# A change to a kernel

A Trainium2 kernel in raw Bass. Each change is traced through the code before it is run; then its result is given, and at the end why.

## The inputs

From the reference program:

~~~python
D_MODEL = 1024
BATCH = 1
SEQ = 512
DEPTH = 2
DEC_BATCH = 1
DEC_SEQ = 64
PAST_LEN = 512
CHUNK = 64
PLE_DIM = 256
HEAD_DIM = 64
NORM_EPS = 1e-6
NEG_BIG = -1e30
TINY = 1e-30
Q_BLOCK = 128
D_FF = 2816
MLA_HEADS = 6
MLA_Q_LORA = 256
MLA_KV_LORA = 128
MLA_NOPE = 64
MLA_ROPE = 32
MLA_V = 64
ROPE_BASE = 10000.0
SWA_HEADS = 6
SWA_KV_HEADS = 2
SWA_WINDOW = 128
SWA_WIN_CHUNKS = SWA_WINDOW // CHUNK
HG_HEADS = 4
HG_KEY = 64
HG_VAL = 64
MLA_IN = MLA_Q_LORA + MLA_KV_LORA + MLA_ROPE
SWA_IN = (SWA_HEADS + 2 * SWA_KV_HEADS) * HEAD_DIM
HG_IN = HG_HEADS * (2 * HG_KEY + 2 * HG_VAL)
D_IN = MLA_IN + SWA_IN + HG_IN
D_MIX = MLA_HEADS * MLA_V + SWA_HEADS * HEAD_DIM + HG_HEADS * HG_VAL
kernel_name = 'hybrid_mla_swa_hgrn2_streaming_step'
_drawn_inputs = setup_inputs
def setup_inputs(seed: int = 0) -> dict:
    key = jax.random.key(seed)
    ks = jax.random.split(key, 40)
    it = iter([ks[j] for j in range(40)])
    nrm = lambda shape, scale: jax.random.normal(next(it), shape, jnp.float32) * scale
    gain = lambda shape: 1.0 + 0.05 * jax.random.normal(next(it), shape, jnp.float32)
    return {
        'x_prompt': nrm((BATCH, SEQ, D_MODEL), 1.0),
        'x_sample': nrm((DEC_BATCH, DEC_SEQ, D_MODEL), 1.0),
        'p_prompt': nrm((DEPTH, BATCH, SEQ, PLE_DIM), 1.0),
        'p_sample': nrm((DEPTH, DEC_BATCH, DEC_SEQ, PLE_DIM), 1.0),
        'cache_mla_ckv': nrm((DEPTH, DEC_BATCH, PAST_LEN, MLA_KV_LORA), 1.0),
        'cache_mla_krope': nrm((DEPTH, DEC_BATCH, PAST_LEN, MLA_ROPE), 1.0),
        'cache_swa_k': nrm((DEPTH, DEC_BATCH, SWA_WINDOW, SWA_KV_HEADS, HEAD_DIM), 1.0),
        'cache_swa_v': nrm((DEPTH, DEC_BATCH, SWA_WINDOW, SWA_KV_HEADS, HEAD_DIM), 1.0),
        'state_hgrn': nrm((DEPTH, DEC_BATCH, HG_HEADS, HG_KEY, HG_VAL), 0.5),
        'ffn1_norm': gain((DEPTH, D_MODEL)),
        'ffn1_up': nrm((DEPTH, D_MODEL, 2 * D_FF), D_MODEL ** -0.5),
        'ffn1_down': nrm((DEPTH, D_FF, D_MODEL), D_FF ** -0.5),
        'mix_norm': gain((DEPTH, D_MODEL)),
        'w_in': nrm((DEPTH, D_MODEL, D_IN), D_MODEL ** -0.5),
        'mla_q_norm': gain((DEPTH, MLA_Q_LORA)),
        'mla_w_uq': nrm((DEPTH, MLA_Q_LORA, MLA_HEADS * (MLA_NOPE + MLA_ROPE)), MLA_Q_LORA ** -0.5),
        'mla_kv_norm': gain((DEPTH, MLA_KV_LORA)),
        'mla_w_ukv': nrm((DEPTH, MLA_KV_LORA, MLA_HEADS * (MLA_NOPE + MLA_V)), MLA_KV_LORA ** -0.5),
        'swa_sinks': nrm((DEPTH, SWA_HEADS), 0.5),
        'hg_lb_logits': nrm((DEPTH, HG_HEADS * HG_KEY), 0.5),
        'hg_out_norm': gain((DEPTH, HG_VAL)),
        'w_out': nrm((DEPTH, D_MIX, D_MODEL), D_MIX ** -0.5),
        'ffn2_norm': gain((DEPTH, D_MODEL)),
        'ffn2_up': nrm((DEPTH, D_MODEL, 2 * D_FF), D_MODEL ** -0.5),
        'ffn2_down': nrm((DEPTH, D_FF, D_MODEL), D_FF ** -0.5),
        'ple_norm': gain((DEPTH, D_MODEL)),
        'ple_gate': nrm((DEPTH, D_MODEL, D_MODEL), D_MODEL ** -0.5),
        'ple_proj': nrm((DEPTH, PLE_DIM, D_MODEL), PLE_DIM ** -0.5),
        'final_norm': gain((D_MODEL,)),
    }
def setup_inputs(seed=0):
    import zlib
    import numpy as np
    out = dict(_drawn_inputs(seed))
    spreads = {}
    factors = {'mla_q_norm': 8.0, 'swa_sinks': 8.0, 'hg_out_norm': 3.408, 'ple_norm': 4.861}
    for name, (base, spread) in spreads.items():
        noise = np.random.default_rng([zlib.crc32(name.encode()), seed]).standard_normal(out[name].shape)
        drawn = base * np.exp(spread * noise) if base else spread * noise
        out[name] = __import__('jax').numpy.asarray(drawn.astype(out[name].dtype))
    for name, factor in factors.items():
        out[name] = (out[name] * factor).astype(out[name].dtype)
    return out
~~~

## The kernel

This version passes the check below. Parts that the changes do not touch are left out, as marked.

~~~python
from contextlib import ExitStack
import numpy as np
import concourse.bass as bass
from concourse import mybir
F32 = mybir.dt.float32
F32R = mybir.dt.float32r
U8 = mybir.dt.uint8
ALU = mybir.AluOpType
ACT = mybir.ActivationFunctionType
AX = mybir.AxisListType
P = 128
DEPTH, D_MODEL, D_FF = 2, 1024, 2816
PROMPT, SAMPLE, PAST = 512, 64, 512
TOK = PROMPT + SAMPLE
HALF = TOK // 2
KD = D_MODEL // P
EPS, TINY = 1e-6, 1e-30
CHUNK_W = KD * P
FF_GROUPS = (8, 8, 6)
ROPE, NOPE = 32, 64
MLA_SCALE = (NOPE + ROPE) ** -0.5
SWA_SCALE = 64 ** -0.5
NEG = -1e30
FAR = 1e33
W_SLOTS, RAW_SLOTS, AHEAD = 4, 2, 3
# ... lines 26 to 42 left out
PAR = dict(mix=0, ffn2=8, ple=16, next=24, q_norm=32, kv_norm=34, hg_out=35, sink=36)
PAR_W = 42
# ... lines 45 to 54 left out
def plan():
    stored, items, uses, freed, raw = {}, {}, {}, [], {}
# ... lines 57 to 62 left out
        stored[name] = len(stored)
# ... lines 64 to 73 left out
        before = PARTS * PAIR_NO[f, g, q]
# ... lines 75 to 119 left out
DR, CH, US, FREED, RAW, AT_PLACE = plan()
N_DR, N_CH, N_PAIRS = len(DR), len(CH), len(PAIR_NO)
ITEM = {i: name for name, i in CH.items()}
PAD_US = -len(US) % 4
N_US = len(US) + PAD_US
# ... lines 125 to 163 left out
    def __init__(self, ctx, nc, name, per, seed=0):
        self.sem = ctx.enter_context(nc.semaphore(name))
        self.per, self.seed = per, seed
    def at(self, layer, count, more=0):
        return layer * self.per + (count + self.seed) + more
def hybrid_step(nc, x_t, p_t, w_all, uq, ukv, par_d, logits_d, cos_sin, ident_d, ones_d, head_ones_d, comb_d,
# ... lines 170 to 172 left out
    with ctx:
        base = -(-nc.sbuf_base // 64) * 64
        top = [base]
        def place(name, shape, dt=F32, at=None):
            size = int(np.prod(shape[1:])) * (1 if dt == U8 else 4)
            offset = top[0] if at is None else at
            if at is None:
                top[0] += -(-size // 32) * 32
            return nc.alloc_sbuf_tensor_at(name, shape, dt, offset=offset)
        T_BYTES = TOK * 4
        h = place("h", [P, KD, TOK])
        region = [top[0], top[0] + 2 * KD * T_BYTES]
        top[0] += 4 * KD * T_BYTES
        w_hi = place("w_hi", [P, W_SLOTS, CHUNK_W], F32R)
        w_lo = place("w_lo", [P, W_SLOTS, CHUNK_W], F32R)
# ... lines 188 to 190 left out
        par = place("par", [P, PAR_W])
# ... lines 192 to 199 left out
        eps = place("eps", [P, 1])
# ... lines 201 to 222 left out
        gate = place("gate", [P, 2, TOK], at=dense_at)
        val = place("val", [P, 2, TOK], at=dense_at + 2 * T_BYTES)
# ... lines 225 to 230 left out
        S = place("S", [P, 2, N_HG + 2, 64])
# ... lines 232 to 243 left out
        def arena(i):
# ... lines 245 to 257 left out
            m.kr = place(f"kr_{i}", [P, TOK], at=hid_at + T_BYTES)
            m.c_root = place(f"c_root_{i}", [P, TOK], at=hid_at + 2 * T_BYTES)
            m.A = place(f"A_{i}", [P, 2, N_HG, 64], at=hid_at + 3 * T_BYTES)
            m.swvT = place(f"swvT_{i}", [P, TOK], at=hid_at + 5 * T_BYTES)
            m.eG = place(f"eG_{i}", [P, 2, TOK], at=hid_at + 6 * T_BYTES)
            m.lv_q = m.eG
            m.qG = place(f"qG_{i}", [P, 2, TOK], at=hid_lo_at)
            m.fx = place(f"fx_{i}", [P, 2, TOK], at=hid_lo_at + 2 * T_BYTES)
            m.lv_e = place(f"lv_e_{i}", [P, 2, TOK], at=hid_lo_at + 2 * T_BYTES)
            m.vT = place(f"vT_{i}", [P, 2, TOK], at=hid_lo_at + 4 * T_BYTES)
            m.kdT = place(f"kdT_{i}", [P, 2, N_HG, 64], at=hid_lo_at + 4 * T_BYTES)
            m.kd = place(f"kd_{i}", [P, 2, TOK], at=hid_lo_at + 6 * T_BYTES)
# ... lines 270 to 272 left out
            def over(name, shape):
                t = place(name, shape, at=off[0])
                off[0] += -(-int(np.prod(shape[1:])) * 4 // 32) * 32
                assert off[0] <= xg_at + 2 * KD * T_BYTES
                return t
            m.kT = over(f"kT_{i}", [P, 2, PROMPT + PAST + SAMPLE])
            m.qT = over(f"qT_{i}", [P, 2, TOK])
            m.prob = over(f"prob_{i}", [P, 2, 2, 512])
            m.probT = over(f"probT_{i}", [P, 2, 2, 512])
            m.scaled_id = over(f"scaled_id_{i}", [P, 2, 2, P])
            m.stat = over(f"stat_{i}", [P, 2, 8])
# ... lines 284 to 292 stand in the diff
            return 2 * (u % (2 if beside_hgrn(u) else 4))
        def beside_hgrn(u):
            return US["ckv"] <= u <= US["swq2"]
        def hg_bank(name):
            return 6 - 2 * (STEPS.index(name) % 2)
        def hg_flat(name):
# ... lines 299 to 309 left out
        def ev(name, per, seed=0):
            return Event(ctx, nc, name, per, seed)
# ... lines 312 to 321 left out
        made = ev("made", N_US, 8)
# ... lines 323 to 332 left out
        inverted = ev("inverted", 4)
        passed = ev("passed", 0)
        const_in = ev("const_in", 0)
        gain_in = ev("gain_in", 0)
        x_in = [ev(f"x_in{t}", 0) for t in range(KD)]
        x_sq = ev("x_sq", 0)
# ... lines 339 to 344 stand in the diff
        last_sq = ev("last_sq", 0)
        last_sum = ev("last_sum", 0)
        last_root = ev("last_root", 0)
        last_inv = ev("last_inv", 0)
        lb_step = ev("lb_step", 0)
        lb_exp = ev("lb_exp", 0)
# ... lines 351 to 405 left out
        h_emb = ev("h_emb", 8)
        y_done = ev("y_done", 0)
        token_half = (slice(0, HALF), slice(HALF, TOK))
        stored = ev("stored", 16 * 10)
# ... lines 410 to 472 left out
        def _(sp):
            m = arenas[0]
            def load(layer, name, wait=True):
                place, no = RAW[name]
                if no > 1 or layer:
                    sp.wait_ge(wlo_ready.sem, wlo_ready.at(layer - (no == 1), BEFORE[name] + 1))
                sp.dma_start(raw_home(name), w_all[layer * N_DR + DR[name]]).then_inc(raw_in[place].sem, 16)
            load(0, ORDER[0])
            for t in range(1, KD, 2):
                sp.dma_start(h[:, t, :], x_t[:, t, :]).then_inc(x_in[t].sem, 16)
            load(0, ORDER[1])
            for dst, src in ((ones[:, :], ones_d), (cs[:, :], cos_sin), (ident[:, :], ident_d),
                             (head_ones[:, :], head_ones_d), (comb[:, :, :], comb_d), (dist[:, :], dist_d),
                             (diag[:, :], diag_d), (lbl[:, :, :], logits_d)):
                sp.dma_start(dst, src).then_inc(const_in.sem, 16)
            for L, m in enumerate(arenas):
                inputs = DR["ffn1.2.up6"]
                for name in ORDER[0 if L else RAW_SLOTS:inputs]:
                    if name == "ffn1.0.down2":
                        sp.wait_ge(made.sem, made.at(L, US["ffn1.0.up8"] + 1))
                    load(L, name)
                sp.wait_ge(made.sem, made.at(L, US["ffn1.2.up0"] + 1))
                if L == 0:
                    sp.dma_start(mask_f[:, :, :], mask_d).then_inc(mask_in.sem, 16)
                sp.dma_start(par[:, :], par_d[L]).then_inc(layer_in.sem, 16)
                sp.dma_start(uq_w[:, :, :, :], uq[L]).then_inc(layer_in.sem, 16)
                sp.dma_start(ckv[:, PROMPT:PROMPT + PAST], ckv_c[L]).then_inc(layer_in.sem, 16)
                sp.dma_start(swk[:, PROMPT:PROMPT + 128], swk_c[L]).then_inc(layer_in.sem, 16)
                sp.dma_start(swv[:, 4, :], swv_c[L]).then_inc(layer_in.sem, 16)
                sp.dma_start(S[:, :, S_SAMPLE, :], hg_s[L]).then_inc(layer_in.sem, 16)
# ... lines 503 to 505 left out
                sp.wait_ge(made.sem, made.at(L, US["swq2"] + 1))
                for a in range(2):
                    sp.dma_start(m.kT[64:96, a, PROMPT:PROMPT + PAST], krope_c[L]).then_inc(late_in.sem, 16)
                sp.dma_start(m.kT[96:100, :, :], late_k_d).then_inc(late_in.sem, 16)
                sp.dma_start(m.qT[96:100, :, :], late_q_d).then_inc(late_in.sem, 16)
                sp.dma_start(m.ukv_w[:, :, :], ukv[L]).then_inc(late_in.sem, 16)
                sp.wait_ge(c_norm.sem, c_norm.at(L, 5))
                sp.dma_start(ckv_o[L, :, 0:PROMPT], ckv[:, 0:PROMPT]).then_inc(stored.sem, 16)
                sp.dma_start(ckv_o[L, :, PROMPT:TOK], ckv[:, PROMPT + PAST:]).then_inc(stored.sem, 16)
                sp.dma_start(krope_o[L], krs[64:96, :]).then_inc(stored.sem, 16)
                sp.wait_ge(drained.sem, drained.at(L, US["swq2"] + 1))
                sp.dma_start(swk_o[L, 0], swk[:, PROMPT - 128:PROMPT]).then_inc(stored.sem, 16)
                sp.dma_start(swk_o[L, 1], swk[:, PROMPT + 64:]).then_inc(stored.sem, 16)
                sp.dma_start(swv_o[L, 0], swv[:, 3, :]).then_inc(stored.sem, 16)
                sp.dma_start(swv_o[L, 1, 0:64], swv[64:128, 4, :]).then_inc(stored.sem, 16)
                sp.dma_start(swv_o[L, 1, 64:128], swv[0:64, 5, :]).then_inc(stored.sem, 16)
                sp.wait_ge(S_ready.sem, S_ready.at(L, S_ready.per))
                sp.dma_start(hg_o[L, 0], S[:, :, N_HG - 2, :]).then_inc(stored.sem, 16)
                sp.dma_start(hg_o[L, 1], S[:, :, S_SAMPLE + 1, :]).then_inc(stored.sem, 16)
                sp.wait_ge(stored.sem, stored.at(L, stored.per))
                by_itself(sp)
                for name in ORDER[n_mix:]:
                    if name == "ffn2.2.up6":
# ... lines 529 to 539 stand in the diff
            act.dma_start(par[:, :], par_d[DEPTH]).then_inc(gain_in.sem, 16)
            for t in range(0, KD, 2):
                act.dma_start(h[:, t, :], x_t[:, t, :]).then_inc(x_in[t].sem, 16)
            act.wait_ge(zeroed.sem, 1)
            act.activation(first_use[:, :], zero[:, 0:1], ACT.Copy)
            def split_hi(layer, n):
                s, name = n % W_SLOTS, ITEM[n]
# ... lines 547 to 556 left out
                if n >= W_SLOTS or layer:
                    signal, count = FREED[(n - W_SLOTS) % N_CH]
                    signal = made if signal == "made" else part_made
                    act.wait_ge(signal.sem, signal.at(layer - (n < W_SLOTS), count))
                if at is None:
                    act.activation(w_hi[:, s, :], raw_home(name), ACT.Copy).then_inc(whi_ready.sem, 1)
                else:
                    count = len(ITEM_PARTS[i])
                    act.activation(item_slot(w_hi, n, count), item_raw(q, i), ACT.Copy).then_inc(whi_ready.sem, 1)
# ... lines 566 to 570 left out
            def root(layer, use, scale, out, k):
                act.wait_ge(made.sem, made.at(layer, US[use] + 1))
# ... lines 573 to 585 left out
            for t in range(KD):
                act.activation(sq8[:, t, :], h[:, t, :], ACT.Square).then_inc(x_sq.sem, 1)
# ... lines 588 to 590 left out
            def ffn(L, f):
                for g, pairs in enumerate(FF_GROUPS):
# ... lines 593 to 601 left out
                    for t in range(pairs):
# ... lines 603 to 615 left out
                        if not split:
                            act.activation(m.hid_hi[:, t, :], val[:, b, :], ACT.Copy).then_inc(hidhi_ready.sem, 1)
# ... lines 618 to 623 left out
                        if f == "ffn2" and g == 2 and t == 3:
                            act.wait_ge(p_in.sem, p_in.at(L, 16))
                            act.activation(p_hi[:, :, :], p_raw[:, :, :], ACT.Copy).then_inc(p_split.sem, 1)
# ... lines 627 to 634 left out
                    for t in range(KD):
                        step(L, CH[f"{f}.{g}.down{t}"])
                        act.wait_ge(drained.sem, drained.at(L, US[f"{f}.{g}.down{t}"] + 1))
                        if f == "ffn1" and t == 0:
                            act.wait_ge(layer_in.sem, layer_in.at(L, layer_in.per))
                        xg_split(t, PAR["mix"] if f == "ffn1" else PAR["ple"], m)
            def mixer_inputs(L):
                for name in W_IN:
# ... lines 643 to 645 left out
                    if name == "q0":
                        act.wait_ge(drained.sem, drained.at(L, US["f1"] + 1))
                        act.activation(m.fx[:, :, :], m.fx[:, :, :], ACT.Exp, scale=-1.0).then_inc(f_exp.sem, 1)
# ... lines 649 to 653 left out
                    if name == "i1":
                        act.wait_ge(G_ready.sem, G_ready.at(L, G_ready.per))
# ... lines 656 to 716 left out
            def softmax_exp(L, u):
# ... lines 718 to 723 left out
                for a in range(1 if v == 4 else 2):
                    if kind == "swa":
                        ins = act.activation(m.prob[:, b, a, 0:nk + 1], score[:, b, a, 0:nk + 1], ACT.Exp,
                                             bias=m.stat[:, b, 2 + a:3 + a], scale=SWA_SCALE,
# ... lines 728 to 730 left out
                    elif v < 4:
                        act.activation(m.prob[:, b, a, 0:nk], s_pair(x)[:, a, 0:nk], ACT.Exp,
                                       bias=m.stat[:, b, 2 + a:3 + a], scale=MLA_SCALE,
                                       accum_out=m.stat[:, b, 4 + a:5 + a]).then_inc(s_free[x % 2].sem, 1)
                    else:
                        act.activation(flat[:, 0:nk], s_flat(x)[:, 0:nk], ACT.Exp, bias=m.stat[:, b, 2:3],
                                       scale=MLA_SCALE, accum_out=m.stat[:, b, 4:5]).then_inc(s_free[x % 2].sem, 2)
# ... lines 738 to 749 left out
            def outputs(L, pair, part):
                cols = out_cols[part]
                act.wait_ge(pv_done.sem, pv_done.at(L, VARIANTS * pair + 4 + part))
                act.activation(m.out_raw[:, out_tile(pair), cols], out_flat[:, cols], ACT.Copy).then_inc(out_copied.sem, 1)
# ... lines 754 to 756 left out
            def attention(L):
# ... lines 758 to 762 left out
                for u in range(UNITS):
                    if u + 1 < UNITS:
                        copy_t(L, u + 1)
                    if u == MEAN_SQUARES:
                        for j in range(2):
                            x = X["M", j]
                            made_wait(act, L, x)
                            act.activation(halves(m.tmp[:, j, :]), s_pair(x)[:, :, 0:HALF], ACT.Sqrt,
                                           bias=eps[:, 0:1]).then_inc(s_free[x % 2].sem, 2)
# ... lines 772 to 779 left out
                    if u == 0:
                        act.wait_ge(O_out.sem, O_out.at(L, 4))
                        act.activation(m.tmp[:, 0:2, :], hk[:, :, :], ACT.Square).then_inc(O_sq.sem, 1)
                    if u == HEAD_HI:
                        act.wait_ge(O_norm.sem, O_norm.at(L, 6))
                        act.activation(m.hid_hi[:, 6:8, :], hk[:, :, :], ACT.Copy).then_inc(O_hi.sem, 1)
                outputs(L, PAIRS - 1, 1)
            for L, m in enumerate(arenas):
# ... lines 788 to 792 left out
                for t in range(KD):
                    step(L, CH[f"out{t}"])
                    act.wait_ge(drained.sem, drained.at(L, US[f"out{t}"] + 1))
                    xg_split(t, PAR["ffn2"], m)
                ffn(L, "ffn2")
                follows = L + 1 < DEPTH
                def handed_on(t):
                    act.wait_ge(h_emb.sem, h_emb.at(L, t + 1))
                    xg_split(t, PAR["next"], arenas[L + 1])
                for half in range(2):
                    step(L, CH[f"proj{half}"])
                    for t in range(4 * half, 4 * half + 4):
                        step(L, CH[f"gate{t}"])
                        if t == 0:
# ... lines 807 to 812 stand in the diff
                        act.activation(gate[:, t % 2, :], gate[:, t % 2, :], ACT.Sigmoid) \
# ... lines 814 to 826 stand in the diff
            dve.memset(eps[:, :], EPS).then_inc(drained.sem, 4)
            dve.memset(sink8[:, :], 0.0)
            dve.memset(lb[:, :], 0.0)
            dve.memset(zero[:, :], 0.0).then_inc(zeroed.sem, 1)
            def split_lo(layer, n):
                s, at = n % W_SLOTS, pair_item(ITEM[n])
                dve.wait_ge(whi_ready.sem, whi_ready.at(layer, n + 1))
                if at is None:
                    dve.tensor_tensor(w_lo[:, s, :], raw_home(ITEM[n]), w_hi[:, s, :].bitcast(F32),
                                      ALU.subtract).then_inc(wlo_ready.sem, 1)
                else:
                    _, _, q, i = at
                    count = len(ITEM_PARTS[i])
                    dve.tensor_tensor(item_slot(w_lo, n, count), item_raw(q, i),
                                      item_slot(w_hi, n, count).bitcast(F32), ALU.subtract).then_inc(wlo_ready.sem, 1)
            def step(layer, n):
                if n + AHEAD < N_CH:
                    split_lo(layer, n + AHEAD)
                elif layer + 1 < DEPTH:
                    split_lo(layer + 1, n + AHEAD - N_CH)
            def inverse(layer, use, roots, out, early=None):
                dve.wait_ge(root_done.sem, root_done.at(layer, roots))
                if early is None:
                    dve.reciprocal(out, out).then_inc(drained.sem, 1)
                    dve.wait_ge(drained.sem, drained.at(layer, US[use] + 1))
                else:
                    dve.reciprocal(out, out).then_inc(inverted.sem, 1)
                    dve.wait_ge(inverted.sem, inverted.at(layer, early))
            def scaled(layer, u, out, more=0):
                dve.wait_ge(made.sem, made.at(layer, u + 1, more * 4))
# ... lines 857 to 879 left out
            def limits():
# ... lines 881 to 890 left out
                dve.reciprocal(lbt[:, 3, :], lbt[:, 3, :]).then_inc(lb_step.sem, 1)
                dve.wait_ge(lb_step.sem, 5)
                dve.tensor_tensor(lbt[:, 1, :], lbt[:, 1, :], lbt[:, 3, :], ALU.mult).then_inc(lb_step.sem, 1)
                dve.tensor_tensor(lbt[:, 2, :], lbt[:, 2, :], lbt[:, 3, :], ALU.mult).then_inc(lb_step.sem, 1)
# ... lines 895 to 899 left out
            def add_product(L, f, g, q, j):
# ... lines 901 to 907 left out
                else:
                    dve.wait_ge(made.sem, made.at(L, v0 + 2 * q + 2))
# ... lines 910 to 920 left out
            def ffn(L, f):
                roots = 1 if f == "ffn1" else 5
                for g, pairs in enumerate(FF_GROUPS):
# ... lines 924 to 933 left out
                    for t in range(pairs):
# ... lines 935 to 954 left out
                        dve.tensor_tensor(to, halves(gated[:, b, :]), to, ALU.mult).then_inc(prod_done.sem, 1)
# ... lines 956 to 990 left out
                    for t in range(KD):
                        u = US[f"{f}.{g}.down{t}"]
                        step(L, CH[f"{f}.{g}.down{t}"])
                        dve.wait_ge(made.sem, made.at(L, u + 1))
                        dve.scalar_tensor_tensor(halves(h[:, t, :]), slot(u), 0.5, halves(h[:, t, :]),
                                                 ALU.mult, ALU.add).then_inc(drained.sem, 1)
# ... lines 997 to 1155 left out
            def products(L, n):
# ... lines 1157 to 1167 left out
                dve.tensor_tensor(part(m.lv_q[:, n % 2, :], True), part(hq[:, j, :], True), part(e, True),
                                  ALU.mult).then_inc(lv_qk.sem, 1)
                dve.tensor_tensor(part(m.lv_k[:, n % 2, :], False), part(hk[:, j, :], False), part(e, False),
                                  ALU.mult).then_inc(lv_qk.sem, 1)
# ... lines 1172 to 1191 left out
            def head_norm(L, u):
                flat = lambda t: t.rearrange("p a n -> p (a n)")
                if u in HEAD_NORM[0:4]:
# ... lines 1195 to 1197 left out
                    dve.reciprocal(part, part).then_inc(O_norm.sem, 1)
                if u == HEAD_NORM[4]:
                    dve.wait_ge(O_norm.sem, O_norm.at(L, 4))
                    dve.scalar_tensor_tensor(flat(hk[:, :, :]), flat(hk[:, :, :]),
                                             par[:, PAR["hg_out"]:PAR["hg_out"] + 1], flat(m.tmp[:, :, :]),
                                             ALU.mult, ALU.mult).then_inc(O_norm.sem, 1)
                if u == HEAD_NORM[5]:
                    dve.wait_ge(O_norm.sem, O_norm.at(L, 5))
                    dve.tensor_tensor(hk[:, :, :], hk[:, :, :], hg[:, :, :], ALU.mult).then_inc(O_norm.sem, 1)
# ... lines 1207 to 1224 left out
            def bias(L, u):
# ... lines 1226 to 1228 left out
                for a in range(2):
# ... lines 1230 to 1240 left out
                    dve.scalar_tensor_tensor(score[rows, b, at, 0:nk], dist[rows, k0:k0 + nk],
                                             -slope / SWA_SCALE, s_pair(x)[rows, a, 0:nk],
                                             ALU.mult, ALU.add).then_inc(s_free[x % 2].sem, 1)
            def bound(L, u):
# ... lines 1245 to 1255 left out
                dve.tensor_scalar(m.stat[:, b, 2:2 + n], m.stat[:, b, 0:n], -SWA_SCALE if kind == "swa" else -MLA_SCALE,
                                  None, ALU.mult).then_inc(bound_done.sem, 1)
            def invert(L, u):
# ... lines 1259 to 1262 left out
                dve.reciprocal(m.stat[:, b, 6:6 + n], m.stat[:, b, 4:4 + n]).then_inc(recip_done.sem, 1)
            def outputs(L, pair, part):
                cols = out_cols[part]
# ... lines 1266 to 1292 left out
            for L, m in enumerate(arenas):
# ... lines 1294 to 1298 left out
                for t in range(KD):
                    step(L, CH[f"out{t}"])
                    u = US[f"out{t}"]
                    dve.wait_ge(made.sem, made.at(L, u + 1))
                    dve.tensor_tensor(halves(h[:, t, :]), slot(u), halves(h[:, t, :]), ALU.add) \
                       .then_inc(drained.sem, 1)
                    if t:
                        xg_rest(L, t - 1, xhi_ready.at(L, 8 + t), PAR["ffn2"], m)
                xg_rest(L, KD - 1, xhi_ready.at(L, 16), PAR["ffn2"], m)
                ffn(L, "ffn2")
                follows = L + 1 < DEPTH
                for half in range(2):
                    step(L, CH[f"proj{half}"])
                    for t in range(4):
                        u = US[f"proj{half}.{t}"]
                        dve.wait_ge(made.sem, made.at(L, u + 1))
                        dve.tensor_copy(halves(pp[:, t, :]), slot(u)).then_inc(drained.sem, 1)
                    for t in range(4 * half, 4 * half + 4):
                        step(L, CH[f"gate{t}"])
                        u = US[f"gate{t}"]
                        if t == 0:
                            inverse(L, "ple.norm", 6, r[:, :], 4)
                        if t == KD - 1 and not follows:
                            continue
                        last = 1 if t == 0 else PAD_US if t == KD - 1 else 0
                        scaled(L, u, halves(gate[:, t % 2, :])).then_inc(drained.sem, 1 + last)
                        if t and follows:
                            xg_rest(L, t - 1, xhi_ready.at(L, 24 + t), PAR["next"], arenas[L + 1])
                        dve.wait_ge(sig_done.sem, sig_done.at(L, t + 1))
                        dve.tensor_tensor(val[:, t % 2, :], gate[:, t % 2, :], pp[:, t % 4, :], ALU.mult) \
                           .then_inc(emb_mul.sem, 1)
                        dve.wait_ge(emb_mul.sem, emb_mul.at(L, t + 1))
                        dve.tensor_tensor(h[:, t, :], h[:, t, :], val[:, t % 2, :], ALU.add) \
                           .then_inc(h_emb.sem, 1)
# ... lines 1333 to 1354 stand in the diff
        @block.gpsimd
        def _(pool):
            m = arenas[0]
            def square(t, sq_count, acc_count):
                if t == 0:
                    pool.tensor_tensor(acc[:, :], h[:, 0, :], h[:, 0, :], ALU.mult).then_inc(acc_done.sem, 1)
                    return
                pool.wait_ge(acc_done.sem, acc_count)
                pool.tensor_tensor(sq[:, :], h[:, t, :], h[:, t, :], ALU.mult).then_inc(sq_done.sem, 1)
                pool.wait_ge(sq_done.sem, sq_count)
                pool.tensor_tensor(acc[:, :], acc[:, :], sq[:, :], ALU.add).then_inc(acc_done.sem, 1)
            def squares(L, set_no, wait, norm, count=KD):
                for t in range(count):
                    wait(t)
                    if t == 0:
                        pool.wait_ge(made.sem, made.at(L, US[norm] + 1))
                    square(t, sq_done.at(L, 7 * set_no + t), acc_done.at(L, 8 * set_no + t))
            def scale_identity(L, u):
# ... lines 1373 to 1380 left out
                pool.tensor_tensor(m.scaled_id[:, b, 0:n, :], ident[:, :].unsqueeze(1).to_broadcast([P, n, P]),
                                   m.stat[:, b, 6:6 + n].unsqueeze(2).to_broadcast([P, n, P]), ALU.mult) \
                    .then_inc(id_ready.sem, 1)
            def combine_weights(L, f, g, q):
# ... lines 1385 to 1391 left out
                for no, (to, x, y, op, i) in enumerate(steps):
                    if q:
                        pool.wait_ge(wlo_ready.sem, wlo_ready.at(L, CH[f"{f}.{g}.pair{q - 1}.{i}"] + 1))
# ... lines 1395 to 1397 left out
            def combine_hidden(L, f, g, t):
# ... lines 1399 to 1406 left out
                pool.tensor_tensor(part(T3), keep[:, k, HALF:TOK], second, ALU.subtract).then_inc(t_done.sem, 1)
                pool.wait_ge(t_done.sem, t_done.at(L, done + 1))
                pool.tensor_tensor(part(T2), keep[:, k, 0:HALF], part(T3), ALU.subtract).then_inc(t_done.sem, 1)
# ... lines 1410 to 1419 left out
            for L, m in enumerate(arenas):
# ... lines 1421 to 1423 left out
                pool.wait_ge(made.sem, made.at(L, US["mix.norm"] + 1))
                pool.wait_ge(drained.sem, drained.at(L, US["ckv"] + 1))
                for lo, hi, to in ((0, PROMPT, 0), (PROMPT, TOK, PROMPT + PAST)):
                    c = ckv[:, to:to + hi - lo]
                    pool.tensor_tensor(acc[:, lo:hi], c, c, ALU.mult).then_inc(c_sq.sem, 1)
                for j, dst in enumerate((sq, m.cq1_sq)):
                    pool.wait_ge(drained.sem, drained.at(L, US[f"cq{j}"] + 1))
                    pool.tensor_tensor(dst[:, :], cq[:, j, :], cq[:, j, :], ALU.mult).then_inc(c_sq.sem, 1)
# ... lines 1432 to 1436 left out
                        .then_inc(k_placed.sem, 1)
                for u in range(UNITS):
                    scale_identity(L, u)
                squares(L, 1, lambda t: pool.wait_ge(drained.sem, drained.at(L, US[f"out{t}"] + 1)), "cq.norm")
                ffn(L, "ffn2")
                squares(L, 2, lambda t: pool.wait_ge(drained.sem, drained.at(L, US[f"ffn2.2.down{t}"] + 1)),
# ... lines 1443 to 1448 stand in the diff
            pe.sem_inc(made.sem, made.seed)
            pe.wait_ge(zeroed.sem, 1)
            for _ in range(WARM):
                pe.matmul(ps[0:64, 7, 0:64], zero[:, :], zero[:, :], start=True, stop=True)
            for parity in range(2):
                pe.sem_inc(s_free[parity].sem, 2)
# ... lines 1455 to 1460 left out
            def dense(n, u, src_hi, src_lo, kts, w_at=lambda k: k * P, wait=None):
                s = n % W_SLOTS
                for k in kts:
                    if wait is not None:
                        wait(k)
                    wh, wl = (w[:, s, w_at(k):w_at(k) + P] for w in (w_hi, w_lo))
                    for i, (w, m) in enumerate(((wh, src_hi), (wh, src_lo), (wl, src_hi))):
                        for c in range(2):
                            ins = pe.matmul(ps[:, bank(u) + c, 0:HALF], w, m[:, k, c * HALF:(c + 1) * HALF],
                                            start=(k == kts[0] and i == 0), stop=(k == kts[-1] and i == 2))
                return ins
            def down_pair(L, f, g, q):
                grp, v0 = split_group(f, g), US[f"{f}.{g}.down0"]
                n = CH[f"{f}.{g}.pair{q}.0"]
                for j, (_, item, weight, op, _) in enumerate(PRODUCTS):
                    i, s = OPS * q + j, (n + item) % W_SLOTS
# ... lines 1477 to 1483 left out
                    for k in range(4):
                        if q == 0:
                            pe.wait_ge(ops_ready.sem, ops_ready.at(L, ready_at + 2 * k))
                        wh, wl = (w[:, s, off + P * k:off + P * k + P] for w in (w_hi, w_lo))
                        for e, (w, x) in enumerate(((wh, m.ops_hi), (wh, ops_lo), (wl, m.ops_hi))):
                            ins = pe.matmul(ps[:, product_bank(v0, i), 0:HALF], w, x[:, op, k, :],
                                            start=(k == 0 and e == 0), stop=(k == 3 and e == 2))
# ... lines 1491 to 1496 stand in the diff
                if layer == 0 and use == "ffn1.norm":
                    pe.wait_ge(const_in.sem, 16 * 8)
                pe.wait_ge(acc_done.sem, acc_count)
                for c in range(2):
                    ins = pe.matmul(ps[:, bank(u) + c, 0:HALF], ones[:, :], acc[:, c * HALF:(c + 1) * HALF],
                                    start=True, stop=True)
                ins.then_inc(made.sem, 1)
# ... lines 1504 to 1506 left out
            def ffn(L, f):
                set_no = 0 if f == "ffn1" else 2
                for g, pairs in enumerate(FF_GROUPS):
                    c0, u0 = CH[f"{f}.{g}.up0"], US[f"{f}.{g}.up0"]
                    def four(i, c, u, first):
                        for q in range(4):
# ... lines 1513 to 1515 left out
                            dense(c + q, uq_, m.xg_hi, m.xg_lo, KT, wait=wait).then_inc(made.sem, 1)
# ... lines 1517 to 1530 left out
                    with pe.Fori(0, KD // 4) as i:
                        for q in range(4):
# ... lines 1533 to 1536 left out
                            dense(d0 + q, v0 + q, m.hid_hi, m.hid_lo, tuple(range(pairs)), wait=wait) \
                                .then_inc(made.sem, 1)
            def mixer_inputs(L):
                for name in W_IN:
# ... lines 1541 to 1547 left out
                    dense(n, u, m.xg_hi, m.xg_lo, KT, wait=wait).then_inc(made.sem, 1)
# ... lines 1549 to 1552 left out
                    if name == "swk":
# ... lines 1554 to 1559 left out
                        ins.then_inc(made.sem, 1)
                    if name == "swv":
                        small_sum(L, "cq.norm", [sq[:, :], m.cq1_sq[:, :]], ones[:, :], c_sq.at(L, 4))
                    if name == "g0":
# ... lines 1564 to 1567 left out
                        turn_blocks(m.swvT[:, :], bank(u)).then_inc(made.sem, 1)
# ... lines 1569 to 1575 left out
            def small_sum(L, use, srcs, lhs, count):
# ... lines 1577 to 1583 left out
                ins.then_inc(made.sem, 1)
# ... lines 1585 to 1619 left out
            def level(L, n, b0):
# ... lines 1621 to 1626 left out
                if n < 2:
                    pe.wait_ge(S_ready.sem, S_ready.at(L, S_ready.per))
# ... lines 1629 to 1680 left out
            def project(L, pr):
                if pr == 0:
                    pe.wait_ge(k_placed.sem, k_placed.at(L, 2))
                    pe.wait_ge(late_in.sem, late_in.at(L, late_in.per))
# ... lines 1685 to 1794 left out
            for L, m in enumerate(arenas):
# ... lines 1796 to 1806 left out
                for t in range(KD):
                    ready(L, CH[f"out{t}"], US[f"out{t}"])
                    dense(CH[f"out{t}"], US[f"out{t}"], m.hid_hi, m.hid_lo, mixed,
                          wait=split if t == 0 else None).then_inc(made.sem, 1)
                ffn(L, "ffn2")
                pe.wait_ge(p_ready.sem, p_ready.at(L, 1))
                for half in range(2):
                    n = CH[f"proj{half}"]
                    for t in range(4):
                        u = US[f"proj{half}.{t}"]
                        ready(L, n, u)
                        dense(n, u, p_hi, p_lo, (0, 1), lambda k, t=t: (2 * t + k) * P).then_inc(made.sem, 1)
                    for t in range(4 * half, 4 * half + 4):
# ... lines 1820 to 1825 stand in the diff
                            norm(L, "ple.norm", L * 32 + 32)
            L, b0 = DEPTH - 1, bank(SUM_SLOT)
            pe.wait_ge(drained.sem, drained.at(L, SUM_SLOT + 1))
            pe.wait_ge(acc_done.sem, acc_done.at(L, 8 * 3 + KD - 1))
            for c, cols in enumerate(token_half):
                pe.matmul(ps[:, b0 + c, 0:HALF], ones[:, :], acc[:, cols], start=True, stop=False)
            for c, cols in enumerate(token_half):
                pe.wait_ge(last_sq.sem, c + 1)
                pe.matmul(ps[:, b0 + c, 0:HALF], ones[:, :], val[:, 0, cols], start=False, stop=True) \
# ... lines 1835 to 1837 left out
def _weights(a):
    out = np.zeros((DEPTH * N_DR, P, CHUNK_W), np.float32)
    for i in range(DEPTH):
        def put(name, block):
            out[i * N_DR + DR[name], :, :block.shape[1]] = block
        for f in ("ffn1", "ffn2"):
            up, down = a[f + "_up"][i], a[f + "_down"][i]
            j = 0
            for g, pairs in enumerate(FF_GROUPS):
# ... lines 1847 to 1861 left out
        cols = {"ckv": w[:, 256:384], "kr": np.concatenate([kr, swapped, kr, swapped], axis=1),
# ... lines 1863 to 1915 left out
def kernel(**inputs):
# ... lines 1917 to 1920 left out
        both = np.concatenate([prompt, sample], axis=0).T
        return both.reshape(-1, P, TOK).transpose(1, 0, 2)
    par = np.zeros((DEPTH + 1, P, PAR_W), np.float32)
# ... lines 1924 to 1976 left out
~~~

## The check

Each version is built for the chip and then run in the instruction-level simulator with its race detector on. The run must end, and the outputs must be finite and agree with the reference within bounds. A version can fail by a data race, a semaphore race, a deadlock, NaN or inf, wrong values, a read of memory that it has not written, or a refusal by the build. The simulator fills memory that was never written with NaN and refuses most reads of bytes that still belong to an earlier tile. The race detector takes semaphore waits and drains, with what follows from them, as order. Queue order serves between TensorE's matmuls and transposes, except in the row-tile case below; on another engine it does not order a compute instruction's write after an earlier compute instruction's read, whatever the distance. It also counts as data races, when nothing orders them, two engines on one PSUM bank and 32-partition quadrant, reads included; two matmuls from different row tiles of one tiling mode into one bank and quadrant; and two Pool instructions in which different Q7 cores both read or both write the same 16 partitions, the cores being counted from each operand's start partition. A wait on an engine's compute instruction covers its earlier compute instructions. Most reads of SBUF or PSUM bytes last written under another tensor's name are refused, padding included.

## Change 1, to the kernel above

~~~diff
--- before.py
+++ after.py
@@ -284,9 +284,11 @@
             m.ukv_w = over(f"ukv_w_{i}", [P, 3, 256])
             return m
         arenas = [arena(i) for i in range(DEPTH)]
+        hg_gain = place("hg_gain", [P, 4, TOK], at=region[0] + KD * T_BYTES)
         sq8 = place("sq8", [P, KD, TOK], at=region[1] + KD * T_BYTES)
         ps = ctx.enter_context(nc.psum_tensor("ps", [P, 8, 512], F32))
         SUM_SLOT = US["gate5"]
+        POOL_TILES = (4, 2)
         def slot(u):
             return ps[:, bank(u):bank(u) + 2, 0:HALF]
         def bank(u):
@@ -339,6 +341,9 @@
         zeroed = ev("zeroed", 0)
         x_add = ev("x_add", 0)
         last_gate = ev("last_gate", 0)
+        first_half = ev("first_half", 0)
+        gained = ev("gained", 0)
+        y_pool = ev("y_pool", 0)
         last_sig = ev("last_sig", 0)
         last_mul = ev("last_mul", 0)
         last_h = ev("last_h", 0)
@@ -529,11 +534,15 @@
                         sp.wait_ge(made.sem, made.at(L, US["ffn2.2.up0"] + 1))
                         sp.dma_start(p_raw[:, :, :], p_t[L]).then_inc(p_in.sem, 16)
                     load(L, name)
-            for c in range(2):
-                for t in range(KD):
-                    sp.wait_ge(y_done.sem, KD * c + t + 1)
-                    sp.dma_start(y_t[:, t, token_half[c]], m.y[:, t, token_half[c]]).then_inc(stored.sem, 16)
-            sp.wait_ge(stored.sem, DEPTH * stored.per + 16 * 2 * KD)
+            for c, mine in enumerate(POOL_TILES):
+                made_y = sum(KD - n for n in POOL_TILES[:c])
+                for t in range(mine, KD, 2):
+                    sp.wait_ge(y_done.sem, made_y + t - mine + 2)
+                    sp.dma_start(y_t[:, t:t + 2, token_half[c]], m.y[:, t:t + 2, token_half[c]]).then_inc(stored.sem, 16)
+                for t in range(0, mine, 2):
+                    sp.wait_ge(y_pool.sem, sum(POOL_TILES[:c]) + t + 2)
+                    sp.dma_start(y_t[:, t:t + 2, token_half[c]], m.y[:, t:t + 2, token_half[c]]).then_inc(stored.sem, 16)
+            sp.wait_ge(stored.sem, DEPTH * stored.per + 16 * KD)
         @block.scalar
         def _(act):
             m = arenas[0]
@@ -807,6 +816,10 @@
                             root(L, "ple.norm", 1.0, r[:, :], 0)
                         if t and follows:
                             handed_on(t - 1)
+                        if 0 < t <= 4 and not follows:
+                            act.wait_ge(h_emb.sem, h_emb.at(L, t))
+                            act.activation(hg_gain[:, t - 1, :], h[:, t - 1, :], ACT.Copy,
+                                           scale=par[:, PAR["next"] + t - 1:PAR["next"] + t]).then_inc(gained.sem, 1)
                         if t == KD - 1 and not follows:
                             continue
                         act.wait_ge(drained.sem, drained.at(L, US[f"gate{t}"] + 1))
@@ -814,13 +827,22 @@
                            .then_inc(sig_done.sem, 1)
                 if follows:
                     handed_on(KD - 1)
-            for c, cols in enumerate(token_half):
+            def last_sigmoid(c):
                 act.wait_ge(last_gate.sem, c + 1)
-                act.activation(gate[:, 1, cols], gate[:, 1, cols], ACT.Sigmoid).then_inc(last_sig.sem, 1)
-            for c, cols in enumerate(token_half):
+                act.activation(gate[:, 1, token_half[c]], gate[:, 1, token_half[c]], ACT.Sigmoid).then_inc(last_sig.sem, 1)
+            def last_square(c):
+                act.wait_ge(last_h.sem, c + 1)
+                act.activation(val[:, 0, token_half[c]], h[:, KD - 1, token_half[c]], ACT.Square).then_inc(last_sq.sem, 1)
+            def last_sqrt(c):
                 act.wait_ge(last_sum.sem, c + 1)
-                act.activation(r[:, cols], slot(SUM_SLOT)[:, c, :], ACT.Sqrt, bias=eps[:, 0:1]) \
+                act.activation(r[:, token_half[c]], slot(SUM_SLOT)[:, c, :], ACT.Sqrt, bias=eps[:, 0:1]) \
                    .then_inc(last_root.sem, 1)
+            last_sigmoid(0)
+            last_square(0)
+            last_sigmoid(1)
+            last_sqrt(0)
+            last_square(1)
+            last_sqrt(1)
         @block.vector
         def _(dve):
             m = arenas[0]
@@ -1333,22 +1355,22 @@
                 if follows:
                     xg_rest(L, KD - 1, xhi_ready.at(L, 32), PAR["next"], arenas[L + 1])
             t, u = KD - 1, US[f"gate{KD - 1}"]
-            dve.wait_ge(made.sem, made.at(DEPTH - 1, u + 1))
             for c, cols in enumerate(token_half):
+                if c == 0:
+                    dve.wait_ge(first_half.sem, 1)
+                else:
+                    dve.wait_ge(made.sem, made.at(DEPTH - 1, u + 1))
                 dve.tensor_tensor(gate[:, 1, cols], slot(u)[:, c, :], r[:, cols], ALU.mult).then_inc(last_gate.sem, 1)
-            for c, cols in enumerate(token_half):
                 dve.wait_ge(last_sig.sem, c + 1)
                 dve.tensor_tensor(val[:, 1, cols], gate[:, 1, cols], pp[:, t % 4, cols], ALU.mult) \
                    .then_inc(last_mul.sem, 1)
                 dve.wait_ge(last_mul.sem, c + 1)
                 dve.tensor_tensor(h[:, t, cols], h[:, t, cols], val[:, 1, cols], ALU.add).then_inc(last_h.sem, 1)
-                dve.wait_ge(last_h.sem, c + 1)
-                dve.tensor_tensor(val[:, 0, cols], h[:, t, cols], h[:, t, cols], ALU.mult).then_inc(last_sq.sem, 1)
             for c, cols in enumerate(token_half):
                 dve.wait_ge(last_root.sem, c + 1)
                 dve.reciprocal(r[:, cols], r[:, cols]).then_inc(last_inv.sem, 1)
                 dve.wait_ge(last_inv.sem, c + 1)
-                for t in range(KD):
+                for t in range(POOL_TILES[c], KD):
                     dve.scalar_tensor_tensor(m.y[:, t, cols], h[:, t, cols],
                                              par[:, PAR["next"] + t:PAR["next"] + t + 1],
                                              r[:, cols], ALU.mult, ALU.mult).then_inc(y_done.sem, 1)
@@ -1443,6 +1465,11 @@
                         "ffn2.norm")
                 squares(L, 3, lambda t: pool.wait_ge(h_emb.sem, h_emb.at(L, t + 1)), "ple.norm",
                         KD if L + 1 < DEPTH else KD - 1)
+            pool.wait_ge(gained.sem, 4)
+            for c, cols in enumerate(token_half):
+                pool.wait_ge(last_inv.sem, c + 1)
+                for t in range(POOL_TILES[c]):
+                    pool.tensor_tensor(m.y[:, t, cols], hg_gain[:, t, cols], r[:, cols], ALU.mult).then_inc(y_pool.sem, 1)
         @block.tensor
         def _(pe):
             m = arenas[0]
@@ -1491,6 +1518,17 @@
                     if j < PARTS:
                         ins.then_inc(part_made.sem, 1)
                 ins.then_inc(made.sem, 2)
+            def by_token_half(n, u):
+                s = n % W_SLOTS
+                for c in range(2):
+                    for k in range(KD):
+                        wh, wl = (w[:, s, k * P:k * P + P] for w in (w_hi, w_lo))
+                        for i, (w, x) in enumerate(((wh, m.xg_hi), (wh, m.xg_lo), (wl, m.xg_hi))):
+                            ins = pe.matmul(ps[:, bank(u) + c, 0:HALF], w, x[:, k, c * HALF:(c + 1) * HALF],
+                                            start=(k == 0 and i == 0), stop=(k == KD - 1 and i == 2))
+                    if c == 0:
+                        ins.then_inc(first_half.sem, 1)
+                ins.then_inc(made.sem, 1 + PAD_US)
             def norm(layer, use, acc_count):
                 u = US[use]
                 free(layer, u)
@@ -1820,6 +1858,9 @@
                         u = US[f"gate{t}"]
                         ready(L, CH[f"gate{t}"], u)
                         last = PAD_US if t == KD - 1 else 0
+                        if t == KD - 1 and L == DEPTH - 1:
+                            by_token_half(CH[f"gate{t}"], u)
+                            continue
                         dense(CH[f"gate{t}"], u, m.xg_hi, m.xg_lo, KT,
                               wait=xg_wait(L * 32 + 25) if t == 0 else None).then_inc(made.sem, 1 + last)
                         if t == 0:
~~~

### Trace

1. Hunks in order.
- Allocation: `hg_gain` `[P, 4, TOK]` at `region[0] + KD * T_BYTES`, no growth of `top`; `POOL_TILES = (4, 2)`.
- Three events: `first_half`, `gained`, `y_pool`.
- SP tail: output DMAs of two tiles each, waiting on `y_done` or `y_pool`; final `stored` count altered.
- ACT gate loop: four scaled copies of `h` into `hg_gain` in the last layer.
- ACT tail: interleaved sigmoid, square, sqrt; ACT now writes `val[:, 0]`.
- DVE tail: first wait is `first_half`; halves run one after the other; square removed; DVE makes only tiles from `POOL_TILES[c]`.
- Pool tail: `m.y` for the remaining tiles.
- PE: `by_token_half` for gate7 of the last layer, then `continue`.

2. Does `hg_gain` lie on live data? The regions are 2 * KD tiles each. `xg_rest(..., arenas[L + 1])` runs while gates still read `m.xg_hi`, so one arena's xg is the other's hid region. The mapping lines are left out. `sq8` sits at `region[1] + KD * T_BYTES` during layer 0's first norm, alongside the filling of arena 0's xg, which fits arena 0 hid at `region[1]` and so arena 1 hid at `region[0]`. Then `hg_gain` covers tiles 0 to 3 of arena 1's hid_lo, idle after ffn2. The home of `m.y` is also unprinted; at `hid_at` its eight tiles would end exactly where `hg_gain` starts, and in xg it would be disjoint. This stays a residual risk, with no printed line showing an overlap.

3. Are earlier accesses to those bytes ordered before ACT's first write? ACT, at t = 1, has waited for `drained` of `ffn2.2.down7`, which follows `made` of the last down matmul reading hid, and for `h_emb.at(L, 1)`, after gate0. The producers of hid came before those matmuls. Names without `m.` such as `pp`, `p_hi`, `gate` serve both layers; in layer 0's gate phase both regions are busy with the two xg sets, so those buffers belong outside. Ordered.

4. Copies: `if 0 < t <= 4 and not follows` gives t = 1, 2, 3, 4. At t = 1 the wait is `h_emb` 1 and the read is `h[:, 0]`; at t = 4 it is 4 and `h[:, 3]`. DVE finishes `h[:, t-1]` in its own iteration t-1, needing `sig_done` t, which ACT gave in iteration t-1. No cycle. `scale=par[:, ...]` is a `[P, 1]` pointer operand, legal on ScalarE. `par` holds layer 1's gains, the same column the DVE output expression uses. `gained` ends at 4, matching Pool's wait.

5. Gate7 matmuls. `by_token_half` runs c = 0 over eight k, 24 matmuls into `bank(u)`, start on the first, stop on the last, then `first_half` +1; c = 1 does the same in `bank(u) + 1`, then `made` + 1 + PAD_US. The old increment was `1 + last` with `last = PAD_US`, equal. `ready(L, CH["gate7"], u)` precedes it. Each chain owns a bank, so `first_mm` of c = 1 cannot clear the bits of c = 0. The skipped tail of the loop body is only the `t == 0` norm. `m` is the enclosing arena, since the inner loop uses `x`.

6. Can DVE reading half 0 collide with PE writing half 1? DVE reads `slot(u)[:, c, :]`, bank `bank(u)`; PE writes `bank(u) + 1`. The Trainium skill's PSUM page places the collision at bank × quadrant, so these are apart. The sum slot is gate5's, two slots away from gate7's under the modulus of 4 (gate units carry no `beside_hgrn` limit), and PE waits `drained` at `SUM_SLOT + 1`. Later ACT's sqrt(0) reads `b0`, and PE's sum for c = 1 writes `b0 + 1`; again separate banks.

7. Tail cycle check. DVE: gate half 0, `last_gate` 1. ACT: sigmoid(0), `last_sig` 1. DVE: product, add, `last_h` 1; then waits `made`, gate half 1, `last_gate` 2. ACT: square(0), `last_sq` 1; sigmoid(1), `last_sig` 2. PE: sum for c = 0. ACT: sqrt(0) after `last_sum` 1. DVE: half 1 add, `last_h` 2. ACT: square(1), then sqrt(1) after PE's second. DVE reciprocals follow. PE's accumulation of c = 0 needs only `last_sq` 1. Everything terminates; the `last_sum` increment is behind left-out lines but untouched.

8. Write after read in the tail. `val[:, 0, cols]` by ACT: last readers were DVE's tile 6 add, covered by `last_h`, which is a later DVE completion. `r[:, cols0]` by sqrt(0): DVE's gate product read it, and sigmoid(0) waited `last_gate` 1. `r[:, cols1]`: sigmoid(1) waited `last_gate` 2. DVE's write of `gate[:, 1]` follows its tile 5 read through the `emb_mul` wait. `val[:, 1]` was read by the tile 5 add; the `last_sig` wait follows `last_gate`, a later DVE instruction, so it is covered.

9. The removed block took `dve.wait_ge(last_h.sem, c + 1)`. DVE later reads `h[:, 7, cols]` it wrote itself. The path is `last_root` ← sqrt ← `last_sum` ← PE ← `last_sq` ← square ← `last_h` c + 1. That replaces the wait for each half.

10. Pool output: waits `gained` 4 and `last_inv` c + 1, reads `hg_gain` and `r`, both SBUF. DVE reads the same `r` half, reads only; the c = 1 reciprocal writes other columns. Writing `m.y`: `last_inv` follows gate7's PE completion and prior DVE and ACT work. Split at c = 0: Pool 0 to 3, DVE 4 to 7; at c = 1: Pool 0, 1, DVE 2 to 7. No tile is doubled or missed.

11. SP counts. c = 0: `made_y` 0, t = 4 waits 2, t = 6 waits 4; `y_pool` 2 and 4 for t = 0 and 2. c = 1: `made_y` = 4, t = 2, 4, 6 wait 6, 8, 10; DVE total is 4 + 6 = 10. `y_pool` wait is 4 + 0 + 2 = 6, Pool total 6. DMAs: 4 + 4 = 8, 16 each, equal to `16 * KD`. Only the complete `stored` total is waited for, so in-flight DMAs sharing it cannot satisfy it early.

12. Values: the output is h * gain * r as before, with the gain product for Pool's tiles made on ACT in fp32; the square is now ACT's Square in fp32. No accuracy loss of weight.

13. Weighing: order, counts and banks close. The riskiest new access is `hg_gain` placed over a region, ordered by `h_emb` and `drained` and, as far as the printed lines show, on the idle hid_lo of arena 1. The forecast is that the version passes, with doubt only over the unprinted homes of `m.y` and the arenas.

Verdict before the run: it passes the check (chance of passing: 85 in 100).

### Result

The version passed the check.

## Why change 1 passed

A near version failed with a data race:

~~~text
PsumBankConflict: PSUM bank conflict (core 0): Activation READ(ps) and the earlier DVE READ(ps) both use PSUM bank 6, partitions 0-31, and nothing orders them: the earlier instruction is DVE instruction #1983 and engine Activation is only synchronized with DVE instructions through #1979.
[cut]
~~~

From that version to this one:

~~~diff
--- before.py
+++ after.py
@@ -289,5 +289,4 @@
         ps = ctx.enter_context(nc.psum_tensor("ps", [P, 8, 512], F32))
         SUM_SLOT = US["gate5"]
-        ROOT_SLOT = US["gate6"]
         POOL_TILES = (4, 2)
         def slot(u):
@@ -344,5 +343,4 @@
         last_gate = ev("last_gate", 0)
         first_half = ev("first_half", 0)
-        last_r = ev("last_r", 0)
         gained = ev("gained", 0)
         y_pool = ev("y_pool", 0)
@@ -840,7 +838,4 @@
                 act.activation(r[:, token_half[c]], slot(SUM_SLOT)[:, c, :], ACT.Sqrt, bias=eps[:, 0:1]) \
                    .then_inc(last_root.sem, 1)
-            def last_copy(c):
-                act.wait_ge(last_inv.sem, c + 1)
-                act.activation(r[:, token_half[c]], slot(ROOT_SLOT)[:, c, :], ACT.Copy).then_inc(last_r.sem, 1)
             last_sigmoid(0)
             last_square(0)
@@ -849,6 +844,4 @@
             last_square(1)
             last_sqrt(1)
-            last_copy(0)
-            last_copy(1)
         @block.vector
         def _(dve):
@@ -1376,10 +1369,10 @@
             for c, cols in enumerate(token_half):
                 dve.wait_ge(last_root.sem, c + 1)
-                dve.reciprocal(slot(ROOT_SLOT)[:, c, :], r[:, cols]).then_inc(last_inv.sem, 1)
+                dve.reciprocal(r[:, cols], r[:, cols]).then_inc(last_inv.sem, 1)
                 dve.wait_ge(last_inv.sem, c + 1)
                 for t in range(POOL_TILES[c], KD):
                     dve.scalar_tensor_tensor(m.y[:, t, cols], h[:, t, cols],
                                              par[:, PAR["next"] + t:PAR["next"] + t + 1],
-                                             slot(ROOT_SLOT)[:, c, :], ALU.mult, ALU.mult).then_inc(y_done.sem, 1)
+                                             r[:, cols], ALU.mult, ALU.mult).then_inc(y_done.sem, 1)
         @block.gpsimd
         def _(pool):
@@ -1475,5 +1468,5 @@
             pool.wait_ge(gained.sem, 4)
             for c, cols in enumerate(token_half):
-                pool.wait_ge(last_r.sem, c + 1)
+                pool.wait_ge(last_inv.sem, c + 1)
                 for t in range(POOL_TILES[c]):
                     pool.tensor_tensor(m.y[:, t, cols], hg_gain[:, t, cols], r[:, cols], ALU.mult).then_inc(y_pool.sem, 1)
~~~

The tightest place is the inverse root in the tail, now read by two engines. It stays in SBUF: `dve.reciprocal(r[:, cols], r[:, cols])` raises `last_inv`, DVE's own products and Pool both wait on `last_inv` at c + 1 and then only read `r[:, cols]`. The second reciprocal writes the other token half. Concurrent SBUF reads by DVE and Pool are no race.

The near version put the reciprocal into PSUM, `slot(ROOT_SLOT)[:, c, :]`. There `last_copy(c)` waited on `last_inv` and read that bank on ACT, while DVE, past the same wait, read the same bank in its `scalar_tensor_tensor` products. `last_inv` orders ACT after the reciprocal but not against those later reads. The message says this: Activation READ against DVE READ on bank 6, with DVE known only through #1979 and the reader at #1983. The message names no source lines, but the lines that differ hold no other Activation read of `ps`, the products are the only DVE reads of that slot after the reciprocal, and without both the version passes: the pair is `last_copy` and a y product.

The deciding rule, in the message and on the skill's PSUM page, is that two engines on one bank and 32-partition quadrant need an order, reads included. The remaining PSUM overlaps in the tail are between different banks, such as the two of one slot: c = 0 and c = 1.

On a chip. No chip run of this version is shown, and a pass in the simulator leaves that open.

The trace in hindsight. The forecast was right. Step 6, on banks, and step 10, `hg_gain` and `r`, "both SBUF", decided it; step 10 covers the exact place where the near version broke.

Steps 2 and 13 rested on left-out lines: the homes of `m.y` and of the arenas. The pass settles those for the simulator: no overlap was refused and no unordered access reported. Step 5 took the body of `ready` and step 7 the increment of `last_sum` from unprinted lines; both held.

Recounts agree: `y_done` 4 + 6 = 10, `y_pool` 4 + 2 = 6, eight DMAs of 16 equal `16 * KD`, and `gained` reaches 4.

To carry over. When a result is shared by two engines after one producer's semaphore, check whether it lies in SBUF or PSUM: in PSUM, two reads of one bank and quadrant by different engines still need an order between them.
